# A change to a kernel

A Trainium2 kernel in raw Bass. Each change is traced through the code before it is run; then its result is given, and at the end why.

## The inputs

From the reference program:

~~~python
D_MODEL = 1024
BATCH = 1
SEQ = 256
DEPTH = 2
DEC_BATCH = 8
DEC_SEQ = 1
PAST_LEN = 2048
PAGE_SIZE = 128
N_EVEN = (DEPTH + 1) // 2
N_ODD = DEPTH // 2
MIX_A = D_MODEL // 2
MIX_B = D_MODEL - MIX_A
HG_HEAD_DIM = 128
HG_HEADS = MIX_A // HG_HEAD_DIM
GDN_HEAD_DIM = 128
GDN_HEADS = MIX_B // GDN_HEAD_DIM
GDN_CONV = 4
POOL_WINDOWS = (2, 4, 8, 16)
POOL_GROUPS = len(POOL_WINDOWS)
POOL_GROUP_DIM = D_MODEL // POOL_GROUPS
POOL_BUF = max(POOL_WINDOWS) - 1
D_FF = ((8 * D_MODEL // 3 + 127) // 128) * 128
IN_EVEN = 4 * MIX_A + 4 * MIX_B + 2 * GDN_HEADS
HG_CHUNK = 32
GDN_CHUNK = 64
EPS = 1e-6
kernel_name = 'hybrid_hgrn2_gdn_pool_decoder_step'
~~~

The reference program's inputs, by name, type and shape:

~~~text
x_prompt: float32 [1, 256, 1024]
x_sample: float32 [8, 1, 1024]
state_hgrn: float32 [1, 8, 4, 128, 128]
state_gdn: float32 [1, 8, 4, 128, 128]
state_gdn_conv: float32 [1, 8, 3, 1536]
state_pool: float32 [1, 8, 15, 1024]
hgrn_lb: float32 [1, 512]
w_in_even: float32 [1, 1024, 4104]
hgrn_norm_w: float32 [1, 128]
gdn_conv_w: float32 [1, 4, 1536]
gdn_a_log: float32 [1, 4]
gdn_dt_bias: float32 [1, 4]
gdn_norm_w: float32 [1, 128]
w_out_even: float32 [1, 1024, 1024]
pool_w_in: float32 [1, 1024, 1024]
pool_w_group: float32 [1, 4, 256, 256]
pool_scale: float32 [1, 1024]
norm_ffn1: float32 [2, 1024]
ffn1_w_gate: float32 [2, 1024, 2816]
ffn1_w_up: float32 [2, 1024, 2816]
ffn1_w_down: float32 [2, 2816, 1024]
norm_mix: float32 [2, 1024]
norm_ffn2: float32 [2, 1024]
ffn2_w_gate: float32 [2, 1024, 2816]
ffn2_w_up: float32 [2, 1024, 2816]
ffn2_w_down: float32 [2, 2816, 1024]
final_norm: float32 [1024]
~~~

## The kernel

This version passes the check below. Parts that the changes do not touch are left out, as marked.

~~~python
from contextlib import ExitStack
import numpy as np
import concourse.bass as bass
from concourse import mybir
F32 = mybir.dt.float32
F32R = mybir.dt.float32r
BF16 = mybir.dt.bfloat16
U16 = mybir.dt.uint16
ALU = mybir.AluOpType
ACT = mybir.ActivationFunctionType
P = 128
EPS = 1e-6
PROMPT, NSAMP = 256, 8
TOK = PROMPT + NSAMP
CH = PROMPT // P
D, DFF = 1024, 2816
# ... lines 17 to 19 left out
HEADS, DH = 4, 128
# ... lines 21 to 27 left out
LEVELS = 7
# ... lines 29 to 48 left out
def build(nc, A, O_):
# ... lines 50 to 56 left out
    with ctx:
# ... lines 58 to 67 left out
        ident = sb("ident", [P, P])
# ... lines 69 to 72 left out
        lvl = sb("lvl", [P, 2 * LEVELS + 1, P], BF16)
# ... lines 74 to 85 left out
        with ExitStack() as ffn_space:
            padding("a_hi_start", 8, ffn_space)
            a_hi = sb("a_hi", [P, KF, ROW], F32R, ffn_space)[:, :, 0:TOK]
            padding("a_lo_start", 0, ffn_space)
            a_lo = sb("a_lo", [P, KF, ROW], F32R, ffn_space)[:, :, 0:TOK]
            sg = sb("sg", [P, 2, TOK], on=ffn_space)
            pr = sb("pr", [P, 2, TOK], on=ffn_space)
        XH = sb("XH", [P, KD * TOK])
        XL = sb("XL", [P, KD * TOK])
        HS1, HS2 = XL[:, 0:512], XL[:, 512:1024]
        PT = sb("PT", [P, 32, TOK])
        C = sb("C", [P, CT, TOK])
        O = sb("O", [P, KD, TOK])
        DEC = sb("DEC", [P, 8, P])
        AT = sb("AT", [P, 8, P])
        qscale = sb("qscale", [P, 1])
# ... lines 102 to 126 left out
        PTf = PT[:, :, :].rearrange("p a b -> p (a b)")
        QP, KS = PTf[:, 16 * TOK:16 * TOK + 1024], PTf[:, 16 * TOK + 1024:16 * TOK + 2048]
        ATT = PTf[:, 16 * TOK + 2048:16 * TOK + 3072].rearrange("p (i n) -> p i n", n=P)
        hnf = hn[:, :, :].rearrange("p a b -> p (a b)")
        QG, TOTS = hnf[:, 0:1024], hnf[:, 1024:2048]
        HVT = PTf[:, 0:1024].rearrange("p (i n) -> p i n", n=P)
        HKT = PTf[:, 1024:2048].rearrange("p (i n) -> p i n", n=P)
        GG = sb("GG", [P, 4, TOK])
# ... lines 135 to 142 left out
        def total(l):
            off = sum(1024 >> (m + 1) for m in range(l))
            return TOTS[:, off:off + (512 >> l)]
# ... lines 146 to 148 left out
        KVH = sb("KVH", [P, 2, 32], F32R)
# ... lines 150 to 159 left out
        ps = ctx.enter_context(nc.psum_tensor("ps", [P, 8, 512], F32))
        psA = ps[:, 4:6, :].rearrange("p b (i n) -> p (b i) n", n=P)
        psC = ps[:, 0:2, :].rearrange("p b (i n) -> p (b i) n", n=P)
# ... lines 163 to 166 left out
        (hi_done, lo_done, used, silu_done, prod_done, ahi_done, alo_done, res_done,
         x_done, sq_done, ss_done, root_done, rstd_done, xwhi_done, xwlo_done,
         gate_done, sg_done, p_ready, const_done,
         pooled, dve_chain, act_chain, pool_chain) = [sem(n) for n in (
             "hi_done", "lo_done", "used", "silu_done", "prod_done", "ahi_done",
             "alo_done", "res_done", "x_done", "sq_done", "ss_done", "root_done", "rstd_done",
             "xwhi_done", "xwlo_done", "gate_done", "sg_done", "p_ready", "const_done", "pooled", "dve_chain",
             "act_chain", "pool_chain")]
        stage_sem = {}
        def st(name):
            if name not in stage_sem:
                stage_sem[name] = sem(name)
            return stage_sem[name]
        PROW = VN[:, 0:2, :].rearrange("p i n -> p (i n)")[:, 0:KD * 23]
        block = ctx.enter_context(nc.Block())
        rstd2 = rstd[:, :].unsqueeze(1).broadcast_to([P, 2, TOK])
        def group_w(half):
            return (DEC, AT)[half][:, :, :].rearrange("p a b -> p (a b)").rearrange("p (a n) -> p a n", n=256)
# ... lines 185 to 206 left out
        def span(c):
            return slice(2 * P - 1, P - 1, -1) if c else slice(0, P)
        def tiles(a, l, side):
            return a.rearrange("p h (j two r) -> p h j two r", two=2, r=1 << l)[:, :, :, side, :]
        turned = [(slice(0, P), slice(0, P)), (slice(P, PROMPT), span(1)), (slice(PROMPT, TOK), slice(PROMPT, TOK))]
# ... lines 212 to 215 left out
        def both(a, step, l, mixed=False):
            h = 1 << l
            dims = [[step, 2], [2 * h, a.shape[1] // (2 * h)], [1, h]]
            if mixed:
                dims[0], dims[1] = dims[1], dims[0]
            return bass.AP(a.tensor, a.offset, [list(a.ap[0])] + dims)
        @block.sync
        def _(sp):
# ... lines 224 to 262 left out
            for n, b in enumerate(PROJ):
                for half in range(2):
                    load(S_PROJ + 2 * n + half, half_block(w_in[0], b, half))
            for q, (n, half) in enumerate(WO):
                load(S_WOUT + q, half_block(w_out[0], n, half))
# ... lines 268 to 272 left out
            for c, half in ((0, 0), (0, 1), (1, 0)):
                sp.wait_ge(st(f"y_ok{half}"), c + 1)
                sp.dma_start(y_prompt[0, c * P:(c + 1) * P, half * 512:(half + 1) * 512],
                             PTf[:, c * D + half * 512:c * D + half * 512 + 512]).then_inc(st("y_out"), 16)
# ... lines 277 to 279 left out
        def even_scalar(act, tick, link, norm, root):
            A = nc.scalar
            def slots(lo, hi):
                for q in range(lo, hi):
                    tick(S_PROJ + q)
            def tap0(c0):
                act.wait_ge(p_ready, c0 // 2 + 2 if c0 == 8 else (2 if c0 == 4 else 4))
                for c in range(c0, c0 + 4):
                    w = C_CONV + (CONV - 1) * CT + c
                    ins = A.activation(conv_acc(c), PT[:, 16 + c, 0:PROMPT], ACT.Identity, scale=par[:, w:w + 1])
# ... lines 290 to 296 left out
            A.activation(GB[:, 6, :], GB[:, 7, :], ACT.Sigmoid).then_inc(st("gate_act"), 1)
            link(A.activation(GB[:, 1, :], GB[:, 0, :], ACT.Abs))
            link(A.activation(GB[:, 3, :], GB[:, 1, :], ACT.Exp, scale=-1.0))
# ... lines 300 to 307 left out
            for g in range(2):
                for c in range(CH):
                    A.activation(C[:, 4 * g:4 * g + 4, c * P:(c + 1) * P], conv_sums(g, c), ACT.Silu)
            A.activation(C[:, 0:8, PROMPT:TOK], C[:, 0:8, PROMPT:TOK], ACT.Silu).then_inc(st("conv_silu"), 1)
            slots(14, 15)
            act.wait_ge(st("tok_T"), 1)
            A.copy(SMALL[:, 0:32], ps[:, 6, 0:32]).then_inc(st("gb_tok"), 1)
# ... lines 315 to 319 left out
            A.copy(SMALL[:, 128:160], ps[:, 7, 32:64]).then_inc(st("bs"), 1)
# ... lines 321 to 326 left out
            A.activation(SMALL[:, 48:56], SMALL[:, 40:48], ACT.Exp, scale=-1.0).then_inc(st("ebt"), 1)
# ... lines 328 to 333 left out
            for c in range(CH):
                A.activation(C[:, 8:12, c * P:(c + 1) * P], conv_sums(2, c), ACT.Silu)
            A.activation(C[:, 8:12, PROMPT:TOK], C[:, 8:12, PROMPT:TOK], ACT.Silu).then_inc(st("conv_silu"), 1)
            def decay_state(j):
                act.wait_ge(st(f"samp_in{j if j < 6 else j - 6}"), 16 if j < 6 else 32)
                h = j % 4
                for b in range(NSAMP):
                    col = SMALL[:, 96 + 8 * h + b:97 + 8 * h + b] if j < 4 else GG[:, h, PROMPT + b:PROMPT + b + 1]
                    ins = A.activation(SV(j)[:, b, :], SV(j)[:, b, :], ACT.Identity, scale=col)
# ... lines 343 to 346 left out
                slots(22 + j, 23 + j)
            act.wait_ge(p_ready, 10)
# ... lines 349 to 365 stand in the diff
            act.wait_ge(st("samp_read"), 1)
            A.copy(READS, ps[:, 6, :]).then_inc(st("read_rows"), 1)
# ... lines 368 to 370 left out
            A.copy(HVT, psD).then_inc(st("tiles_copied"), 1)
            act.wait_ge(st("samp_vn"), 1)
            A.copy(KVH[:, 0, :].rearrange("p (h b) -> p h b", h=4), C[:, 4:8, PROMPT:TOK])
            A.copy(KVH[:, 1, :], WV[:, 0, :]).then_inc(st("kv_hi"), 1)
            slots(31, 32)
            act.wait_ge(st("kv_T"), 1)
            for h in range(HEADS):
                ins = A.activation(KM[:, h, :], ps[0:96, 6, 256:384], ACT.Identity, scale=headm[:, h:h + 1])
            ins.then_inc(st("km"), 1)
            gates = [lambda: A.activation(PT[:, 12:16, :], PT[:, 12:16, :], ACT.Sigmoid),
                     lambda: A.activation(PT[:, 28:32, :], PT[:, 28:32, :], ACT.Silu).then_inc(st("gates"), 1)]
            def read_rows(y):
                act.wait_ge(st("samp_read"), y + 2)
                A.copy(HREADS[y], ps[:, 7, 0:128]).then_inc(st("read_rows"), 1)
            for l in range(1, LEVELS):
                act.wait_ge(st("inv_x"), l)
                if l == 1:
                    act.wait_ge(st("inv"), 1)
                A.copy(X, psX).then_inc(st("inv_xc"), 1)
                if l > 1:
                    act.wait_ge(st("inv_u"), l - 1)
                    for side, bank in ((0, psV), (1, psT)):
                        if l < LEVELS - 1:
                            ins = A.copy(tiles(UP, l, side), tiles(bank, l, side))
                        else:
                            ins = A.copy(U[:, 4 * side:4 * side + 4, :], bank)
                    ins.then_inc(st("inv"), 1)
                if l == 3:
                    act.wait_ge(p_ready, 16)
                    gates[0]()
                if l == 1:
                    act.wait_ge(st("kv3"), 1)
                    A.copy(KVH[:, 0, :], SMALL[:, 192:224])
                    A.copy(KVH[:, 1, :].rearrange("p (h b) -> p h b", h=4), PT[:, 8:12, PROMPT:TOK])\
                        .then_inc(st("kv_hi"), 1)
                if l == LEVELS - 1:
                    gates[1]()
                    read_rows(1)
                    act.wait_ge(st("gates"), 1)
                    A.activation(PT[:, 12:16, :], PT[:, 12:16, :], ACT.Identity, scale=par[:, C_HGN:C_HGN + 1])
                    A.activation(PT[:, 28:32, :], PT[:, 28:32, :], ACT.Identity, scale=par[:, C_GDN:C_GDN + 1])\
                        .then_inc(st("gates"), 1)
                if l in READ:
                    decay_state(READ[l])
                if l == 4:
                    read_rows(0)
            act.wait_ge(st("s1_mm"), 1)
            A.copy(S1[:, :, :], psA[:, 0:4, :]).then_inc(st("s1"), 1)
            act.wait_ge(st("tiles_T"), 5)
            A.copy(HKT, psC).then_inc(st("tiles_copied"), 1)
            act.wait_ge(st("hs_mm"), 1)
            A.copy(HS1, ps[:, 2, :]).then_inc(st("hs1"), 1)
# ... lines 423 to 425 left out
            A.activation(hn[:, 0:4, 0:PROMPT], psC.rearrange("p (h c) t -> p h (c t)", h=4), ACT.Square)
# ... lines 427 to 430 left out
            A.activation(RN[:, 0:HALF], ps[:, 2, 0:HALF], ACT.Sqrt, bias=eps[:, 0:1], scale=1.0 / DH).then_inc(st("norm_root"), 1)
            samples_stored(act, (4, 5))
            def round_o(tiles):
                for k in tiles:
                    act.wait_ge(st("o_norm"), k + 1)
                    A.copy(x_hi[:, k, :], O[:, k, :]).then_inc(st("o_hi"), 1)
            round_o(range(2))
            act.wait_ge(st("o_mm"), 1)
            for c in range(CH):
# ... lines 440 to 443 left out
            A.activation(RN2[:, 0:HALF], ps[:, 6, 0:HALF], ACT.Sqrt, bias=eps[:, 0:1], scale=1.0 / DH).then_inc(st("norm_root"), 1)
# ... lines 445 to 463 left out
        def _(act):
            chain = [0]
            def link(ins):
                chain[0] += 1
                ins.then_inc(act_chain, 1)
                act.wait_ge(act_chain, chain[0])
            def tick(s, i=None):
# ... lines 471 to 476 left out
                nc.scalar.copy(w_hi[:, w % SPL, :], raw[:, w % RAW, :]).then_inc(hi_done, 1)
# ... lines 478 to 481 left out
            def scaled(n, d):
                out = parts(n)[0][:, d, :] if n < 6 else XH[:, d * TOK:(d + 1) * TOK]
                nc.scalar.activation(out, x[:, d, :], ACT.Identity,
                                     scale=par[:, 8 * n + d:8 * n + d + 1]).then_inc(xwhi_done, 1)
            def norm(n, tiles=range(KD)):
                if tiles[0] == 0:
                    nc.scalar.activation(seed[:, :], eps[:, 0:1], ACT.Sqrt)
                for z in tiles:
# ... lines 490 to 500 left out
            def ffn(n):
                s0, b0 = S_FFN[n], NB * n
                def silu(b, i=None):
# ... lines 504 to 506 left out
                    nc.scalar.activation(sg[:, :, :], pr[:, :, :], ACT.Silu).then_inc(silu_done, 1)
                def round_a(b, i=None):
                    act.wait_ge(prod_done, v(b + 1, i, 2))
                    f = 2 * (b - b0) if i is None else i * 4 + 2 * (b - b0)
                    nc.scalar.copy(a_hi[:, bass.ds(f, 2), :], pr[:, :, :]).then_inc(ahi_done, 1)
# ... lines 512 to 556 left out
            def quarter(s, y):
                nc.scalar.copy(w_hi[:, s, y * BLK:(y + 1) * BLK], raw[:, s, y * BLK:(y + 1) * BLK])\
# ... lines 559 to 596 left out
            for c in range(CH):
                act.wait_ge(st("y_T"), 2 * c + 1)
                nc.scalar.activation(PTf[:, c * D:c * D + 512], ps[:, 2 + 2 * c, :], ACT.Identity,
                                     scale=rinv[:, c:c + 1]).then_inc(st("y_ok0"), 1)
# ... lines 601 to 604 left out
        def even_vector(dve, tick, link, residual, weighted, root_inverse):
# ... lines 606 to 611 left out
            def slots(lo, hi):
                for q in range(lo, hi):
# ... lines 614 to 616 left out
            def tap(c0, j):
                back = CONV - 1 - j
                for c in range(c0, c0 + 4):
                    w = C_CONV + j * CT + c
                    acc = conv_acc(c)[:, back:PROMPT]
                    ins = V.scalar_tensor_tensor(acc, PT[:, 16 + c, 0:PROMPT - back], par[:, w:w + 1], acc, ALU.mult,
                                                 ALU.add)
                return ins
# ... lines 625 to 632 stand in the diff
            dve.wait_ge(st("ab_in"), 48)
            V.tensor_tensor(WAB[:, :, 0:8], WAB[:, :, 0:8], par[:, 8:16].unsqueeze(2).broadcast_to([P, KD, 8]), ALU.mult)\
                .then_inc(st("wab"), 1)
# ... lines 636 to 644 left out
            for to, tok in turned:
                ins = V.tensor_copy(GB[:, 7, to], ps[0:8, 7, tok])
# ... lines 647 to 668 left out
            dve.wait_ge(p_ready, 6)
            def wall(j):
                return par[:, C_CONV + j * CT:C_CONV + (j + 1) * CT].unsqueeze(2).broadcast_to([P, CT, NSAMP])
# ... lines 672 to 674 left out
            link(V.tensor_tensor(cs, PT[:, 16:28, PROMPT:TOK], wall(CONV - 1), ALU.mult))
# ... lines 676 to 684 left out
            for y in range(2):
                ins = V.tensor_tensor(SMALL[0:8, 256 + 32 * y:288 + 32 * y].rearrange("p (h b) -> p h b", h=4),
                                      GB[:, 5 + y, PROMPT:TOK].unsqueeze(1).broadcast_to([8, 4, NSAMP]),
                                      ident[0:8, 4 * y:4 * y + 4].unsqueeze(2).broadcast_to([8, 4, NSAMP]), ALU.mult)
# ... lines 689 to 726 left out
            def by_chunk(a):
                return a[:, :, :].rearrange("p (c h) n -> p c h n", c=CH)
            def masks(a):
                return a[:, :, :].unsqueeze(2).broadcast_to([P, CH, 4, P])
# ... lines 731 to 748 left out
            smp = slice(PROMPT, TOK)
# ... lines 750 to 764 left out
            def kv_parts(y, keys, values):
# ... lines 766 to 768 left out
                hi = KVH[:, :, :].bitcast(F32)
                k3, v3 = KV3[:, 0], KV3[:, 1]
                V.tensor_copy(k3[:, 0:2, :], hi[:, 0, :].unsqueeze(1).broadcast_to([P, 2, 32]))
                V.tensor_copy(v3[:, 0:3:2, :], hi[:, 1, :].unsqueeze(1).broadcast_to([P, 2, 32]))
                V.tensor_tensor(hb(k3[:, 2, :]), keys, hb(hi[:, 0, :]), ALU.subtract)
                V.tensor_tensor(hb(v3[:, 1, :]), values, hb(hi[:, 1, :]), ALU.subtract).then_inc(st("kv3"), 1)
            def kv_rows(y):
# ... lines 776 to 778 left out
                if y:
                    V.tensor_tensor(KM[:, :, :], ps[0:96, 7, 256:384].unsqueeze(1).broadcast_to([96, HEADS, P]),
                                    headm[:, :].unsqueeze(2).broadcast_to([96, HEADS, P]), ALU.mult)
                V.tensor_tensor(VM[:, :, :], ps[0:96, 7, 384:512].unsqueeze(1).broadcast_to([96, NSAMP, P]),
                                diagm[:, :].unsqueeze(2).broadcast_to([96, NSAMP, P]), ALU.mult)\
                    .then_inc(st("kv_rows"), 1)
            idb = ident[:, :].unsqueeze(1).broadcast_to([P, 8, P])
            def mask(m, n=4):
                return lvl[:, m, :].bitcast(U16).unsqueeze(1).broadcast_to([P, n, P])
            def halves(m, l, side, n=4):
                return half_cols(lvl[:, m, :].bitcast(U16), l, side).unsqueeze(1).broadcast_to([P, n, P >> (l + 1), 1 << l])
            def parts_of(bank, l):
                v = bank.rearrange("p h (c j r) -> p h c j r", c=CH, r=1 << l)
                return v[:, :, 0], v[:, :, 1]
            def merge(a, l, bank):
                c0, c1 = parts_of(bank, l)
# ... lines 795 to 803 stand in the diff
            link(V.tensor_copy(UP, idb[:, 0:4, :]))
            slots(27, 28)
            dve.wait_ge(st("gdn_in"), 1)
            for side, m in ((0, LEVELS), (1, 0)):
                ins = V.copy_predicated(tiles(UP, 1, side), halves(m, 1, side), tiles(AT[:, 0:4, :], 1, side))
# ... lines 809 to 811 left out
            V.copy_predicated(T[:, 4:8, :], mask(LEVELS), psX)
            V.copy_predicated(T[:, 0:4, :], mask(0), psX).then_inc(st("inv_tc"), 1)
            slots(29, 30)
# ... lines 815 to 822 stand in the diff
            for z in range(2):
                for bh in range(2):
                    ins = V.tensor_copy(HQ4[:, :, z, bh, :, 2 * z + bh], hq[:, :, z, bh, :])
# ... lines 826 to 833 left out
            V.memset(ATT[:, :, :], 0.0).then_inc(st("hg_merge"), 1)
            dve.wait_ge(st("read_T"), 1)
            V.tensor_copy(hbb(hb(rdq)), rd[:, :, :, :, 0])
# ... lines 837 to 857 stand in the diff
                dve.wait_ge(st("samp_dec"), j + 1)
                dve.wait_ge(st("samp_outer"), j + 1)
                V.tensor_tensor(SV(j), SV(j), psD, ALU.add).then_inc(st("samp_new"), 1)
            kv_rows(0)
# ... lines 862 to 867 stand in the diff
                elif r == LEVELS - 1:
                    dve.wait_ge(st("inv"), r)
                    V.copy_predicated(tiles(U[:, 4:8, :], r, 1), halves(r, r, 1), tiles(psT, r, 1))
                    V.copy_predicated(tiles(U[:, 0:4, :], r, 0), halves(LEVELS + r, r, 0), tiles(psT, r, 0))\
                        .then_inc(st("inv"), 1)
                if r == LEVELS:
                    dve.wait_ge(st("tiles_T"), 4)
                    read_columns(1)
                    V.tensor_tensor(KT[:, :, :], psA, SMALL[:, 80:88].unsqueeze(2).broadcast_to([P, 8, P]), ALU.mult)\
                        .then_inc(st("kt"), 1)
                    dve.wait_ge(st("vn_mm"), 1)
                    V.tensor_tensor(VN[:, 0:4, :], psB[:, 0:4, :], beta[:, 0:4].unsqueeze(2).broadcast_to([P, 4, P]),
                                    ALU.mult).then_inc(st("vn"), 1)
                dve.wait_ge(st("hg_att"), r + 1)
                if r == 0:
# ... lines 883 to 891 stand in the diff
                new_state(r)
                if r == 1:
                    kv_parts(1, hb(SMALL[:, 192:224]), PT[:, 8:12, smp])
# ... lines 895 to 902 left out
            dve.wait_ge(st("qk4"), 4)
            V.tensor_tensor(WV[:, 2, :], ps[:, 7, 128:160], vn, ALU.mult)
# ... lines 905 to 911 stand in the diff
            link(V.tensor_tensor(VN[:, 4:8, :], psA[:, 4:8, :],
                                 SMALL[:, 52:56].unsqueeze(2).broadcast_to([P, 4, P]), ALU.mult))
            V.tensor_tensor(VT[:, 4:8, :], VT[:, 4:8, :], VN[:, 4:8, :], ALU.subtract).then_inc(st("rhs1"), 1)
            dve.wait_ge(st("s1"), 1)
            V.tensor_tensor(S2[:, :, :], S1[:, :, :], SMALL[:, 68:72].unsqueeze(2).broadcast_to([P, 4, P]), ALU.mult)
            dve.wait_ge(st("hs1"), 1)
            dve.wait_ge(st("hg_tot"), 1)
            link(V.tensor_tensor(hs2v, hs1v, totc, ALU.mult))
            dve.wait_ge(st("vn_mm"), 2)
            dve.wait_ge(st("rhs1"), 1)
            V.tensor_tensor(VN[:, 4:8, :], psB[:, 0:4, :], beta[:, 4:8].unsqueeze(2).broadcast_to([P, 4, P]), ALU.mult)\
                .then_inc(st("vn"), 1)
            dve.wait_ge(st("hs_mm"), 2)
            V.tensor_tensor(HS2, HS2, ps[:, 3, :], ALU.add).then_inc(st("hs2"), 1)
            dve.wait_ge(st("gates"), 2)
            dve.wait_ge(st("norm_sq"), 2)
            V.tensor_tensor(O[:, 0:4, 0:PROMPT], psC.rearrange("p (h c) t -> p h (c t)", h=4),
                            PT[:, 12:16, 0:PROMPT], ALU.mult)
            V.tensor_tensor(O[:, 0:4, smp], O[:, 0:4, smp], PT[:, 12:16, smp], ALU.mult).then_inc(st("o_gated"), 1)
# ... lines 931 to 956 left out
            for c in range(CH):
                V.tensor_tensor(O[:, 4:8, c * P:(c + 1) * P], psA[:, 4 * c:4 * c + 4, :], PT[:, 28:32, c * P:(c + 1) * P],
                                ALU.mult)
            V.tensor_tensor(O[:, 4:8, smp], O[:, 4:8, smp], PT[:, 28:32, smp], ALU.mult).then_inc(st("o_gated"), 1)
# ... lines 961 to 982 left out
        def odd_vector(dve, tick, link, residual, root_inverse):
# ... lines 984 to 994 left out
            V.tensor_tensor(SMALL[:, 64:128].rearrange("p (g n) -> p g n", g=4), ps[:, 1, 0:64].rearrange("p (g n) -> p g n", g=4),
                            cnt[:, :, 15:16].broadcast_to([P, 4, 16]), ALU.mult).then_inc(st("hist_sums"), 1)
            end = PAD + PROMPT
            for m, gi in enumerate(GROUPS):
                pair, w = slice(2 * gi, 2 * gi + 2), WINDOWS[gi]
                dve.wait_ge(used, S_PIN + 2 * m + 2)
                z = (2 * m + 2) % 8
                V.tensor_tensor(up[:, pair, PAD:], ps[:, z:z + 2, 0:TOK], rstd2, ALU.mult).then_inc(st("pool_u"), 1)
# ... lines 1003 to 1006 left out
                for step in range(gi + 1):
                    back = 1 << step
                    lo = 2 * back - 1
# ... lines 1010 to 1032 left out
        def _(dve):
            chain = [0]
            def link(ins):
                chain[0] += 1
                ins.then_inc(dve_chain, 1)
                dve.wait_ge(dve_chain, chain[0])
# ... lines 1039 to 1056 left out
            def weighted(n, z):
                dve.wait_ge(xwhi_done, 8 * n + z + 1)
                d = tile_of(n, z)
                hi, lo = parts(n)
# ... lines 1061 to 1067 left out
            def ffn(n):
# ... lines 1069 to 1076 left out
                def factor(b, i=None):
                    dve.wait_ge(silu_done, v(b + 1, i, 2))
                    nc.vector.tensor_tensor(sg[:, :, :], sg[:, :, :], rstd2, ALU.mult).then_inc(sg_done, 1)
# ... lines 1080 to 1194 left out
            nc.vector.tensor_tensor(PTf[:, 2 * D:2 * D + KD * NSAMP].rearrange("p (k b) -> p k b", k=KD),
                                    XH[:, :].rearrange("p (k t) -> p k t", k=KD)[:, :, PROMPT:TOK],
                                    rsam[:, :].unsqueeze(1).broadcast_to([P, KD, NSAMP]), ALU.mult).then_inc(st("y_ok1"), 1)
        def even_tensor(pe, mm, three, blk_slot, first_slots, xw_slot):
            tr = nc.tensor.transpose
# ... lines 1200 to 1202 left out
            def slots(lo, hi):
                for q in range(lo, hi):
# ... lines 1205 to 1207 left out
                    elif n >= 2 and q % 2 == 0:
                        pe.wait_ge(p_ready, n - 1)
# ... lines 1210 to 1256 left out
            for y, t0 in ((0, 4), (1, 0)):
                if y:
                    pe.wait_ge(st("qk_n"), 1)
                for h in range(4):
                    rows = slice(32 * h, 32 * h + 32)
                    for i in range(2):
                        one = 32 * h + 4 * t0 + 8 * i
                        ins = mm(ps[:, 4 + h, i * HALF:(i + 1) * HALF], ident[rows, one:one + 1].broadcast_to([32, P]),
# ... lines 1265 to 1279 left out
            for i, (c, h) in enumerate(ch):
                ins = tr(psB[:, i, :], C[:, 8 + h, c * P:(c + 1) * P], ident[:, :])
# ... lines 1282 to 1284 left out
            for i in range(8):
                ins = tr(psA[:, i, :], AT[:, i, :], ident[:, :])
# ... lines 1287 to 1291 left out
            def kv_rows(y):
# ... lines 1293 to 1295 left out
                for z in range(2):
                    ins = tr(ps[0:96, 7 if y or z else 6, 256 + 128 * z:384 + 128 * z], KV3[:, z].rearrange("p a b -> p (a b)"),
                             ident[:, :])
# ... lines 1299 to 1313 left out
            for h in range(4):
                ins = tr(ps[:, 6, h * P:(h + 1) * P], READS[:, h * P:(h + 1) * P], ident[:, :])
            ins.then_inc(st("read_T"), 1)
            slots(30, 31)
            pe.wait_ge(p_ready, 15)
            for i, (h, c) in enumerate(hc):
                ins = tr(psD[:, i, :], PT[:, 8 + h, c * P:(c + 1) * P], ident[:, :])
# ... lines 1321 to 1323 left out
            def read_back(y):
                pe.wait_ge(st("read_rows"), y + 2)
                tr(ps[:, 7, 256 + y * P:256 + (y + 1) * P], HREADS[y], ident[:, :]).then_inc(st("read_T"), 1)
            for r in range(LEVELS + 1):
                inverse = 1 <= r < LEVELS
                if r == 1:
                    pe.wait_ge(p_ready, 16)
                if inverse:
                    pe.wait_ge(st("inv_tc"), r)
                    for h in range(4):
                        ins = mm(psX[:, h, :], AT[:, h, :], both(T[:, 4 + h, :], (1 << r) - 512, r), start=True, stop=True)
                    ins.then_inc(st("inv_x"), 1)
                if 2 <= r < LEVELS:
                    for c, bank in ((1, psV), (0, psT)):
                        for h in range(4):
                            ins = tr(bank[:, h, :], T[:, 4 * (1 - c) + h, :], ident[:, :])
                    ins.then_inc(st("inv_u"), 1)
                if r == LEVELS:
                    pe.wait_ge(st("inv"), LEVELS)
                    for i, (c, h) in enumerate(ch):
                        ins = tr(psA[:, i, :], C[:, 4 + h, c * P:(c + 1) * P], ident[:, :])
# ... lines 1345 to 1348 left out
                    ins.then_inc(st("vn_mm"), 1)
                if r == 0:
                    pe.wait_ge(st("hg_q"), 1)
                    pe.wait_ge(st("tiles_copied"), 2)
                else:
                    pe.wait_ge(st("hg_merge"), r + 1)
# ... lines 1355 to 1365 stand in the diff
                    for h in range(4):
                        if r < LEVELS - 1:
                            ins = mm(psT[:, h, :], UP[:, h, :], X[:, h, :], start=True, stop=True)
                        else:
# ... lines 1370 to 1376 stand in the diff
                    key_query(1)
                    kv_rows(1)
# ... lines 1379 to 1400 left out
                ins = mm(psA[:, h, :], KT[:, h, :], VN[:, h, :], start=True, stop=True)
            ins.then_inc(st("s1_mm"), 1)
# ... lines 1403 to 1409 stand in the diff
                ins = mm(psA[:, 4 + h, :], C[:, 4 + h, P:2 * P], S1[:, h, :], start=True, stop=True)
            ins.then_inc(st("s1_mm"), 1)
            pe.wait_ge(st("tiles_copied"), 3)
            pe.wait_ge(st("samp_new"), 8)
            for y in range(2):
                for h in range(4):
                    ins = mm(ps[:, 2 + y, h * P:(h + 1) * P], HKT[:, 2 * h + y, :], HVT[:, 2 * h + y, :], start=True,
# ... lines 1417 to 1420 left out
                ins = mm(psB[:, h, :], U[:, h, :], VT[:, 4 + h, :], start=True, stop=True)
            ins.then_inc(st("vn_mm"), 1)
# ... lines 1423 to 1432 stand in the diff
                for i in range(2):
                    for h in range(4):
# ... lines 1435 to 1437 left out
            def factors(y, f):
                pe.wait_ge(st("norm_r"), y + 2)
                for h in range(4):
                    rows = slice(32 * h, 32 * h + 32)
                    for i in range(2):
                        row = 32 * h + 8 * i
                        ins = mm(ps[:, 4 * y + h, i * HALF:(i + 1) * HALF], ident[rows, row:row + 1].broadcast_to([32, P]),
# ... lines 1445 to 1463 left out
            for q, (n, half) in enumerate(WO):
# ... lines 1465 to 1468 left out
                for k4 in range(4):
                    k = 4 * half + k4
                    if (q, k4) == (0, 1):
                        mean_squares(1, 6)
                    if (q, k4) == (1, 2):
# ... lines 1474 to 1477 left out
                    for j in range(2):
                        ins = three(ps[:, 2 * n + j, 0:TOK], s, k4 * BLK + j * P, x_hi[:, k, :], x_lo[:, k, :],
                                    k == 0, k == KD - 1)
                ins.then_inc(used, 1)
        def odd_tensor(pe, mm, three, first_slots, xw_slot):
            tr = nc.tensor.transpose
# ... lines 1484 to 1509 left out
        def _(pe):
            mm = nc.tensor.matmul
            def three(out, s, c0, hi, lo, first, last):
                wh = w_hi[:, s % SPL, c0:c0 + P]
                wl = w_lo[:, s % SPL, c0:c0 + P]
                out, hi, lo = out[:, ::-1], hi[:, ::-1], lo[:, ::-1]
                mm(out, wh, hi, start=first, stop=False)
                mm(out, wh, lo, start=False, stop=False)
                return mm(out, wl, hi, start=False, stop=last)
            def blk_slot(s, half, banks, i=None, k_wait=None, hi=x_hi, lo=x_lo, order=range(KD)):
# ... lines 1520 to 1651 left out
        def _(pool):
            G = nc.gpsimd
            n_chain = [0]
            def link(ins):
                n_chain[0] += 1
                ins.then_inc(pool_chain, 1)
                pool.wait_ge(pool_chain, n_chain[0])
            link(G.memset(ident[:, :], 0.0))
            G.affine_select(out=ident[:, :], in_=ident[:, :], compare_op=ALU.not_equal, fill=1.0, base=0,
# ... lines 1661 to 1684 left out
            G.memset(lvl[:, 0:2 * LEVELS, :], 0.0)
            link(G.tensor_copy(lvl[:, 2 * LEVELS, :], ident[:, :]))
            for l in range(LEVELS):
# ... lines 1688 to 1690 left out
                for m, side, lo, hi in ((l, 1, 0, h - 1), (LEVELS + l, 0, h, 2 * h - 1)):
                    part = lvl[:, m, :].rearrange("p (j two r) -> p j two r", two=2, r=h)[:, :, side, :]
                    link(G.memset(part, 1.0))
                    link(G.affine_select(out=part, in_=part, compare_op=ALU.is_ge, fill=0.0, base=-lo,
                                         pattern=pat, channel_multiplier=1))
                    link(G.affine_select(out=part, in_=part, compare_op=ALU.is_ge, fill=0.0, base=hi,
                                         pattern=neg, channel_multiplier=-1))
            link(G.memset(qscale[:, :], 1.0))
            for h in range(4):
                ins = G.memset(qscale[32 * h:32 * h + 16, :], DH ** -0.5)
# ... lines 1701 to 1736 left out
            pool.wait_ge(p_ready, 6)
            G.tensor_copy(CROW.rearrange("p (c r) -> p c r", c=CT), PT[:, 16:16 + CT, PROMPT - 3:TOK]).then_inc(st("crow"), 1)
            pool.wait_ge(st("crow"), 1)
            pool.dma_start(conv_p[:, :], CROW).then_inc(st("conv_rows_out"), 16)
            pool.wait_ge(st("hg_g"), 1)
# ... lines 1742 to 1749 stand in the diff
                ins = G.tensor_tensor(out, *sides, ALU.mult)
                if l < LEVELS - 1:
                    link(ins)
# ... lines 1753 to 1764 left out
            pool.dma_start(hg_p[0, 0].rearrange("h k v -> k h v"), HS2.rearrange("p (h n) -> p h n", h=4))\
# ... lines 1766 to 1770 left out
            for half in range(2):
                pool.wait_ge(used, S_FFN[2] + 10 + 12 * half)
                pool.dma_start(group_w(half), pool_grp[0, 2 * half:2 * half + 2]
# ... lines 1774 to 1791 left out
_OUTS = [(1, PROMPT, D), (P, KD * NSAMP), (1, 1, HEADS, DH, DH), (1, 1, HEADS, DH, DH), (P, CT * (CONV - 1 + NSAMP)),
         (P, KD * (PBUF + NSAMP)), (1, NSAMP, HEADS, DH, DH), (1, NSAMP, HEADS, DH, DH), (1, NSAMP, CONV - 2, 3 * MIX),
# ... lines 1794 to 1826 left out
    arrays, ins, outs = {}, [], []
# ... lines 1828 to 1836 left out
~~~

## The check

Each version is built for the chip and then run in the instruction-level simulator with its race detector on. The run must end, and the outputs must be finite and agree with the reference within bounds. A version can fail by a data race, a semaphore race, a deadlock, NaN or inf, wrong values, a read of memory that it has not written, or a refusal by the build. The simulator fills memory that was never written with NaN and refuses most reads of bytes that still belong to an earlier tile. The race detector takes semaphore waits and drains, with what follows from them, as order. Queue order serves between TensorE's matmuls and transposes, except in the row-tile case below; on another engine it does not order a compute instruction's write after an earlier compute instruction's read, whatever the distance. It also counts as data races, when nothing orders them, two engines on one PSUM bank and 32-partition quadrant, reads included; two matmuls from different row tiles of one tiling mode into one bank and quadrant; and two Pool instructions in which different Q7 cores both read or both write the same 16 partitions, the cores being counted from each operand's start partition. A wait on an engine's compute instruction covers its earlier compute instructions. Most reads of SBUF or PSUM bytes last written under another tensor's name are refused, padding included.

## Change 1, to the kernel above

~~~diff
--- before.py
+++ after.py
@@ -349,17 +349,20 @@
             act.wait_ge(st("conv"), 2)
             act.wait_ge(st("crow"), 1)
             qa, fa = PT[:, 0:4, :], PT[:, 4:8, :]
-            qpv = QP.rearrange("p (h t) -> p h t", h=4)
-            ksv = KS.rearrange("p (h t) -> p h t", h=4)
-            A.activation(GG[:, :, :], fa, ACT.Sigmoid).then_inc(st("hg_g"), 1)
-            A.activation(ksv, fa[:, :, 0:PROMPT], ACT.Sigmoid, scale=-1.0)
+            qpv, ksv = [a.rearrange("p (c h t) -> p c h t", c=CH, h=4) for a in (QP, KS)]
+            for to, tok in turned:
+                ins = A.activation(GG[:, :, to], fa[:, :, tok], ACT.Sigmoid)
+            ins.then_inc(st("hg_g"), 1)
+            for c in range(CH):
+                A.activation(ksv[:, c], fa[:, :, span(c)], ACT.Sigmoid, scale=-1.0)
             A.activation(SMALL[:, 192:224].rearrange("p (h b) -> p h b", h=4), fa[:, :, PROMPT:TOK],
                          ACT.Sigmoid, scale=-1.0)
             slots(26, 27)
             act.wait_ge(st("tiles_T"), 1)
             A.copy(VT[:, :, :], psB).then_inc(st("tiles_copied"), 1)
             slots(27, 28)
-            A.activation(qpv, qa[:, :, 0:PROMPT], ACT.Silu)
+            for c in range(CH):
+                A.activation(qpv[:, c], qa[:, :, span(c)], ACT.Silu)
             A.activation(SMALL[:, 224:256].rearrange("p (h b) -> p h b", h=4), qa[:, :, PROMPT:TOK],
                          ACT.Silu).then_inc(st("hg_in"), 1)
             slots(28, 30)
@@ -625,8 +628,9 @@
             def evac(n):
                 dve.wait_ge(used, S_PROJ + 2 * n + 2)
                 b, z = PROJ[n], proj_bank(n)
-                V.tensor_tensor(PT[:, 2 * b:2 * b + 2, :], ps[:, z:z + 2, 0:TOK], rstd2, ALU.mult)\
-                    .then_inc(p_ready, 1)
+                for to, tok in turned if b in (4, 5) else [(slice(0, TOK), slice(0, TOK))]:
+                    ins = V.tensor_tensor(PT[:, 2 * b:2 * b + 2, to], ps[:, z:z + 2, tok], rstd2[:, :, tok], ALU.mult)
+                ins.then_inc(p_ready, 1)
             slots(0, 2)
             root_inverse(1)
             evacuate(0)
@@ -795,9 +799,7 @@
                 V.copy_predicated(tiles(a[:, 4:8, :], l, 0), halves(LEVELS + l, l, 0), c0)
                 return V.copy_predicated(tiles(a[:, 0:4, :], l, 1), halves(l, l, 1), c1)
             def merge_att(l):
-                return V.copy_predicated(tiles(ATT, l, 1),
-                                         halves(l, l, 1, 8),
-                                         tiles(psC, l, 1))
+                return merge(ATT, l, psC[:, 0:4, :])
             dve.wait_ge(st("conv_rows_out"), 16)
             V.tensor_copy(T[:, :, :], idb)
             slots(26, 27)
@@ -815,8 +817,8 @@
             dve.wait_ge(st("hg_in"), 1)
             link(V.tensor_scalar(SMALL[:, 224:256], SMALL[:, 224:256], DH ** -0.5, None, ALU.mult))
             V.tensor_tensor(WV[:, 3, :], SMALL[:, 192:224], SMALL[:, 224:256], ALU.mult).then_inc(st("samp_kq"), 1)
-            link(V.scalar_tensor_tensor(QG.rearrange("p (h t) -> p h t", h=4), QP.rearrange("p (h t) -> p h t", h=4),
-                                        DH ** -0.5, GG[:, :, 0:PROMPT], ALU.mult, ALU.mult))
+            link(V.scalar_tensor_tensor(*[a.rearrange("p (c h t) -> p c h t", c=CH, h=4) for a in (QG, QP)], DH ** -0.5,
+                                        GG[:, :, 0:PROMPT].rearrange("p h (c t) -> p c h t", c=CH), ALU.mult, ALU.mult))
             V.tensor_scalar(QP, QP, DH ** -0.5, None, ALU.mult).then_inc(st("hg_q"), 1)
             dve.wait_ge(st("qk_zero"), 2)
             hq = SMALL[:, 224:256].rearrange("p (y z bh bl) -> p y z bh bl", y=2, z=2, bh=2)
@@ -837,21 +839,18 @@
             link(V.tensor_tensor(hbb(hb(tmp2)), hbb(C[:, 8:12, smp]), rd[:, :, :, :, 1], ALU.subtract))
             V.tensor_tensor(vn, tmp2, SMALL[:, 128:160], ALU.mult).then_inc(st("samp_vn"), 1)
             kv_parts(0, C[:, 4:8, smp], hb(vn))
-            g = GG[:, :, 0:PROMPT]
             def level_update(l):
                 half = 1 << l
-                n = 1024 // (2 * half)
+                n = 512 // half
                 if l == 0:
-                    gv = g.rearrange("p h (j two) -> p h j two", two=2)
-                    lb, rb = gv[:, :, :, 0], gv[:, :, :, 1]
-                    q4 = QG.rearrange("p (h j two) -> p h j two", h=4, two=2)[:, :, :, 1]
-                    k4 = KS.rearrange("p (h j two) -> p h j two", h=4, two=2)[:, :, :, 0]
+                    k4, q4 = [bass.AP(a.tensor, a.offset + y, [list(a.ap[0]), [512 + 1 - 2 * y, 2], [P, 4], [2, P // 2]])
+                              for y, a in ((0, KS), (1, QG))]
+                    lb, rb = [bass.AP(GG, GG[:, :, :].offset + y, [list(GG[:, :, :].ap[0]), [P + 1 - 2 * y, 2], [TOK, 4], [2, P // 2]])
+                              for y in (0, 1)]
                 else:
-                    tv = total(l - 1).rearrange("p (j two) -> p j two", two=2)
-                    q4 = QG.rearrange("p (j two r) -> p j two r", two=2, r=half)[:, :, 1, :]
-                    k4 = KS.rearrange("p (j two r) -> p j two r", two=2, r=half)[:, :, 0, :]
-                    lb = tv[:, :, 0].unsqueeze(2).broadcast_to([P, n, half])
-                    rb = tv[:, :, 1].unsqueeze(2).broadcast_to([P, n, half])
+                    k4, q4 = both(KS[:, 0:512], 512 + half, l), both(QG[:, half:half + 512], 512 - half, l)
+                    lb, rb = [bass.AP(t.tensor, t.offset + y, [list(t.ap[0]), [n + 1 - 2 * y, 2], [2, n // 2], [0, half]])
+                              for y, t in ((0, total(l - 1)), (1, total(l - 1)))]
                 V.tensor_tensor(k4, k4, rb, ALU.mult).then_inc(st("hg_k"), 1)
                 V.tensor_tensor(q4, q4, lb, ALU.mult).then_inc(st("hg_lvl"), 1)
             def new_state(j):
@@ -862,6 +861,10 @@
             evacuate(15)
             for r in range(LEVELS + 1):
                 if 1 <= r < LEVELS:
+                    dve.wait_ge(st("hg_lvl"), r - 1)
+                    dve.wait_ge(st("hg_merge"), r + 1)
+                    dve.wait_ge(st("hg_att"), r + 1)
+                    merge_att(r - 1).then_inc(st("hg_merge"), 1)
                     dve.wait_ge(st("inv_t"), r)
                 if 1 <= r < LEVELS - 1:
                     merge(T, r, psT).then_inc(st("inv_tc"), 1)
@@ -883,9 +886,10 @@
                     dve.wait_ge(st("hg_merge"), 1)
                     V.copy_predicated(ATT[:, :, :], mask(2 * LEVELS, 8), psC).then_inc(st("hg_merge"), 1)
                 else:
-                    dve.wait_ge(st("hg_lvl"), r - 1)
-                    dve.wait_ge(st("hg_merge"), r + 1)
-                    merge_att(r - 1).then_inc(st("hg_merge"), 1)
+                    if r == LEVELS:
+                        dve.wait_ge(st("hg_lvl"), r - 1)
+                        dve.wait_ge(st("hg_merge"), r + 1)
+                        merge_att(r - 1).then_inc(st("hg_merge"), 1)
                     if r == 2:
                         dve.wait_ge(st("hg_tot"), 1)
                     level_update(r - 1)
@@ -905,7 +909,7 @@
             link(V.tensor_tensor(hb(WV[:, 4, :]), hb(ps[:, 7, 160:192]), PT[:, 8:12, smp], ALU.mult))
             V.tensor_tensor(O[:, 4:8, smp], hb(rdq), hb(WV[:, 2, :]), ALU.add).then_inc(st("so"), 1)
             V.tensor_tensor(O[:, 0:4, smp], hb(SMALL[:, 256:288]), hb(WV[:, 4, :]), ALU.add).then_inc(st("so"), 1)
-            totc = total(LEVELS - 1).rearrange("p (h c) -> p h c", h=4)[:, :, 1:2].broadcast_to([P, 4, P])
+            totc = total(LEVELS - 1)[:, 4:8].unsqueeze(2).broadcast_to([P, 4, P])
             hs1v, hs2v = [a.rearrange("p (h n) -> p h n", h=4) for a in (HS1, HS2)]
             dve.wait_ge(st("s1_mm"), 2)
             dve.wait_ge(st("ebt"), 1)
@@ -1355,11 +1359,16 @@
                     if r > 1:
                         pe.wait_ge(st("hg_lvl"), r - 1)
                 def attention(lo, hi):
-                    for i in range(lo, hi):
-                        ins = mm(psC[:, i, :], KS[:, i * P:(i + 1) * P], (QG if r else QP)[:, i * P:(i + 1) * P], start=True,
-                                 stop=True)
+                    for h in range(lo, hi):
+                        one, two = slice(h * P, (h + 1) * P), slice((4 + h) * P, (5 + h) * P)
+                        if r:
+                            ins = mm(psC[:, h, :], both(KS[:, one], 512 + (1 << (r - 1)), r - 1, True),
+                                     both(QG[:, two], (1 << (r - 1)) - 512, r - 1), start=True, stop=True)
+                        else:
+                            mm(psC[:, h, :], KS[:, one], QP[:, one], start=True, stop=True)
+                            ins = mm(psC[:, 4 + h, :], KS[:, two], QP[:, two], start=True, stop=True)
                     return ins
-                attention(0, 4)
+                attention(0, 4).then_inc(st("hg_att"), 1)
                 if inverse:
                     pe.wait_ge(st("inv_xc"), r)
                     pe.wait_ge(st("inv"), r)
@@ -1370,7 +1379,6 @@
                             ins = mm(psT[:, h, :], X[:, h, :], both(U[:, h, :], 512 + (1 << r), r, True), start=True,
                                      stop=True)
                     ins.then_inc(st("inv_t"), 1)
-                attention(4, 8).then_inc(st("hg_att"), 1)
                 if r == 5:
                     read_back(0)
                 if r == 2:
@@ -1403,7 +1411,7 @@
             pe.wait_ge(st("hg_k"), LEVELS)
             pe.wait_ge(st("hg_merge"), LEVELS + 2)
             for i in range(8):
-                ins = tr(psC[:, i, :], KS[:, i * P:(i + 1) * P], ident[:, :])
+                ins = tr(psC[:, i, :], KS[:, (4 * (i % 2) + i // 2) * P:(4 * (i % 2) + i // 2 + 1) * P], ident[:, :])
             ins.then_inc(st("tiles_T"), 1)
             pe.wait_ge(st("s1"), 1)
             for h in range(4):
@@ -1423,10 +1431,10 @@
             pe.wait_ge(st("hs1"), 1)
             pe.wait_ge(st("hg_lvl"), LEVELS)
             for h in range(4):
-                mm(psC[:, 2 * h, :], HVT[:, 2 * h, :], ATT[:, 2 * h, :], start=True, stop=True)
-                q1 = QG[:, (2 * h + 1) * P:(2 * h + 2) * P]
+                mm(psC[:, 2 * h, :], HVT[:, 2 * h, :], ATT[:, h, :], start=True, stop=True)
+                q1 = QG[:, (4 + h) * P:(5 + h) * P][:, ::-1]
                 mm(psC[:, 2 * h + 1, :], HS1[:, h * P:(h + 1) * P], q1, start=True, stop=False)
-                ins = mm(psC[:, 2 * h + 1, :], HVT[:, 2 * h + 1, :], ATT[:, 2 * h + 1, :], start=False, stop=True)
+                ins = mm(psC[:, 2 * h + 1, :], HVT[:, 2 * h + 1, :], ATT[:, 4 + h, ::-1], start=False, stop=True)
             ins.then_inc(st("ho_mm"), 1)
             def mean_squares(y, bank):
                 pe.wait_ge(st("norm_sq"), y + 2)
@@ -1742,8 +1750,8 @@
             for l in range(LEVELS):
                 out = total(l)
                 if l == 0:
-                    gv = GG[:, :, 0:PROMPT].rearrange("p h (j two) -> p h j two", two=2)
-                    out, sides = out.rearrange("p (h j) -> p h j", h=4), (gv[:, :, :, 0], gv[:, :, :, 1])
+                    gv = GG[:, :, 0:PROMPT].rearrange("p h (c j two) -> p c h j two", c=CH, two=2)
+                    out, sides = out.rearrange("p (c h j) -> p c h j", c=CH, h=4), (gv[:, :, :, :, 0], gv[:, :, :, :, 1])
                 else:
                     tv = total(l - 1).rearrange("p (j two) -> p j two", two=2)
                     sides = (tv[:, :, 0], tv[:, :, 1])
~~~

### Trace

1. Hunks in order.
- Scalar: KS and QP become chunk-major, and GG, KS and QP have chunk 1 reversed; `hg_g` moves to the third GG write.
- Vector `evac`: blocks 4 and 5 (PT tiles 8 to 11) are written in three `turned` pieces.
- `merge_att` becomes `merge(ATT, l, psC[:, 0:4, :])`.
- The QG product gets a c, h, t view.
- `level_update` gets signed two-chunk patterns.
- For r = 1..6 the merge moves ahead of `inv_t`; r = 7 keeps it late.
- `totc` becomes columns 4:8.
- PE: `attention` uses one matmul per head for r > 0; `hg_att` moves before the inverse work; the KS transposes, the final QG/ATT reads and Pool's level-0 totals are reindexed.

2. Does every GG, KS and QP byte get written? `span(1)` is 255..128 and `span(0)` is 0..127. GG receives 0..127, then 128..255 from reversed tokens, then 256..263 unchanged. KS and QP each receive 2 x 4 x 128 = 1024 columns. DVE waits for `hg_in`, which follows them on Activation. Pool waits for `hg_g`, now on the last GG write, which covers the earlier two. Sample columns keep their positions.

3. Are the values turned the same way? Blocks 4 and 5 are PT tiles 8 to 11. `psD[:, i, :]` transposes `PT[:, 8 + h, c * P...]` into HVT, so HVT chunk 1 has reversed token rows. Sample uses read `PT[:, 8:12, smp]`, copied in natural order. The three pieces cover 264 columns, and `p_ready` is on the last. That agrees with reversed KS.

4. Level 0 by hand. k4 starts at 0 with chunk step 513: even positions in chunk 0, odd in chunk 1. In reversed chunk 1 the odd position is the earlier token, so keys are right. q4 starts at 1 with chunk step 511: odd, then even. `rb` starts at GG+1, step 127: odd, then even, the later gates for keys. `lb` starts at 0, step 129: even, then odd, the earlier gates for queries. All shapes are [P,2,4,64].

5. Level 1: half = 2, n = 256, and `total(0)` has 512 entries, 256 per chunk. `lb` is at 0 and 257, `rb` at 1 and 256. k4 begins at 0 and 514, q4 at 2 and 512. Counts are [2,128,2] on every side. Level 6: half = 64, n = 8, `total(5)` has 16 entries; k4 begins at 0 and 576, q4 at 64 and 512, counts [2,4,64]. The end of k4 is 576 + 384 + 63 = 1023, inside KS. `total(6)` has 8 entries in c, h order, so `[:, 4:8]` is chunk 1. Pool's `p (c h j)` output supplies that order, and contiguous pairing never crosses a head.

6. Are rows and columns of the joint attention right? At r = 1 the stationary pattern is [2,64],[513,2],[1,1]: even rows are chunk 0 keys, odd rows chunk 1 keys. The moving pattern starts in chunk 1 at side 0, then steps -511 to chunk 0 side 1. The output has 64 chunk 1 query columns, then 64 chunk 0 ones. `parts_of` names these c0 and c1; `merge` sends c0 to ATT[4:8] side 0 with mask LEVELS+l and c1 to ATT[0:4] side 1 with mask l. Pool builds mask l over rows 0..h-1 and mask LEVELS+l over rows h..2h-1, exactly the matching key rows. Cross-chunk products are masked away. At r = 7 the patterns have j = 1, half = 64 and still cover 128 by 128. For h = 3 at r = 1 the last key is 384 + 513 + 126 = 1023.

7. Which updates has r seen? PE at r waits `hg_lvl` for r-1, so levels 0..r-2 are applied: the same recurrence. r = 0 fills eight psC tiles from KS and QP, and the diagonal mask reads all eight. Later merges read only bank 0.

8. Can the moved merge wait for ever? ATT's memset makes `hg_merge` 1, r = 0 makes it 2. DVE at r = 1 waits for 2 and for `hg_att` 2. PE reaches attention(1) after `inv_tc` 1 and `hg_merge` 2, both already supplied. It raises `hg_att` before waiting for `inv_xc` or `inv`, so DVE does not wait on the inverse. At r = 4 DVE needs `hg_lvl` 3 and `hg_merge` 5, supplied in r = 3. After r = 7 the count is 9 = `LEVELS + 2`, which PE requires.

9. Does the early `hg_att` expose a race? Attention(r+1) writes bank 0 only after `hg_merge` r+2, hence after the merge read bank 0. `level_update(r-1)` still waits for `hg_att` r+1, which covers all four matmuls reading KS and QG. The removed later signal also covered the psT matmuls, but DVE waits for `inv_t` r for every r = 1..6 separately. During the merge PE may write psT. Its bank is in left-out lines; psC is banks 0 and 1 by its printed view, and attention left psC[4:8] at r = 0 unread until DVE's diagonal copy while psT follows only at r = 1. No printed line puts psT on bank 0.

10. Final products. Transposes use tile 4*(i%2)+i//2: i = 1 gives tile 4, chunk 1 head 0, matching HKT[2h+c]. For chunk 1, `ATT[:, 4 + h, ::-1]` restores query order while its key rows stay reversed like HVT. `q1` is reversed too, so both sums into psC[2h+1] share natural order. The accumulation starts with start=True and follows with False in the same tile; the next head's start clears bits only after this group is closed.

11. Operand legality. The new tensor_tensor operands have three free dims, as the Trainium skill's page "DVE: scalar operands, raw-bit mode, write accounting and state across instructions" describes for the three-pattern layout. The scalar_tensor_tensor for QG reads GG with steps 128, 264, 1, which do not merge: three free dims together with an immediate, where before it had two. The same page says that the three 3-D layout has no immediate; it does not give the layout of this instruction. That question stays open; no printed line shows such a use passing. Negative chunk steps match the existing `both(T...)`. Mask and data shapes for l = 0 are [P,4,64,1].

12. Weighing: order, counts, reversal and masks all agree. The riskiest new access is the early merge of psC bank 0, closed by `dve.wait_ge(st("hg_att"), r + 1)` before it and PE's `hg_merge` wait after it. What remains is a possible build refusal of the three-dim QG product. The forecast is a pass, with refusal as the main alternative.

Verdict before the run: it passes the check (chance of passing: 70 in 100).

### Result

The version was refused by the build.

~~~text
AssertionError: scalar_tensor_tensor: in1 lowers to [[1056, 128], [128, 2], [264, 4], [1, 128]], which has 3 free dimensions of more than one element; the compiler back end takes at most two besides the partition dimension (contiguous dimensions merge: slice or rearrange the operand so that they do, or issue one scalar_tensor_tensor per outer index) (the compiler back end: "ScalarTensorTensor instruction requires 2D or 3D inputs")
  line 1842, in kernel: build(nc, ins, outs)
  line 1036, in build: @block.vector
  line 1182, in _: even_vector(dve, tick, link, residual, weighted, root_inverse)
  line 820, in even_vector: link(V.scalar_tensor_tensor(*[a.rearrange("p (c h t) -> p c h t", c=CH, h=4) for a in (QG, QP)], DH ** -0.5,
~~~

## Trying a fix

Step 11 left this open. `in1` is the GG view: its steps 128, 264 and 1 leave three free dimensions, one over the limit of two, because of the added chunk dimension. The repair here is one `scalar_tensor_tensor` per chunk, with `link` on the last; no other printed use has this slip.

~~~diff
--- before.py
+++ after.py
@@ -818,6 +818,8 @@
             link(V.tensor_scalar(SMALL[:, 224:256], SMALL[:, 224:256], DH ** -0.5, None, ALU.mult))
             V.tensor_tensor(WV[:, 3, :], SMALL[:, 192:224], SMALL[:, 224:256], ALU.mult).then_inc(st("samp_kq"), 1)
-            link(V.scalar_tensor_tensor(*[a.rearrange("p (c h t) -> p c h t", c=CH, h=4) for a in (QG, QP)], DH ** -0.5,
-                                        GG[:, :, 0:PROMPT].rearrange("p h (c t) -> p c h t", c=CH), ALU.mult, ALU.mult))
+            for c in range(CH):
+                qgc, qpc = [a[:, 512 * c:512 * c + 512].rearrange("p (h t) -> p h t", h=4) for a in (QG, QP)]
+                ins = V.scalar_tensor_tensor(qgc, qpc, DH ** -0.5, GG[:, :, c * P:(c + 1) * P], ALU.mult, ALU.mult)
+            link(ins)
             V.tensor_scalar(QP, QP, DH ** -0.5, None, ALU.mult).then_inc(st("hg_q"), 1)
             dve.wait_ge(st("qk_zero"), 2)
~~~

Each product now covers [P,4,128]: GG keeps steps 264 and 1, and the QG and QP slices are contiguous. Together they write all 1024 columns. `link` waits on the second product, which covers the first, before QP is scaled in place; the chain grows by one as before. The remaining risk is a fault that the early refusal hid, in the later signed patterns or the moved merge. The traced counts and masks agree, so a pass is likelier. Chance of passing: 77 in 100.

The patched version was refused by the build.

~~~text
AssertionError: matmul: the stationary operand (lhsT) lowers to [[8448, 128], [2, 64], [513, 2]], which must be a [K, M] pattern with exactly one free dimension (got 3 dims including the partition dim); slice or rearrange lhsT so its free dims merge (the compiler back end: "RHS AP can only have one free dimension")
  line 1519, in build: @block.tensor
  line 1630, in _: even_tensor(pe, mm, three, blk_slot, first_slots, xw_slot)
  line 1373, in even_tensor: attention(0, 4).then_inc(st("hg_att"), 1)
  line 1367, in attention: ins = mm(psC[:, h, :], both(KS[:, one], 512 + (1 << (r - 1)), r - 1, True),
~~~

### A second try, on top of the first

The first fault is gone: the build now gets past `even_vector` and stops in `even_tensor`, at a fault that it hid. The stationary operand lowers to free dims [2, 64] and [513, 2], where exactly one is allowed. At r = 1, `both(KS[:, one], 512 + (1 << (r - 1)), r - 1, True)` alternates chunk 0 and chunk 1 keys with steps 513 then -511, so no single step covers it. The printed passing uses of `both` are moving operands. A repair needs one contiguous key tile per matmul while keeping the 128 columns per head that `merge` reads. Chunk 1 keys times its 64 side 0 queries fill columns 0:64; chunk 0 keys times its 64 side 1 queries fill 64:128. The masks already choose the matching key rows, so neither layout nor merges change.

~~~diff
--- before.py
+++ after.py
@@ -1365,6 +1365,7 @@
                         one, two = slice(h * P, (h + 1) * P), slice((4 + h) * P, (5 + h) * P)
                         if r:
-                            ins = mm(psC[:, h, :], both(KS[:, one], 512 + (1 << (r - 1)), r - 1, True),
-                                     both(QG[:, two], (1 << (r - 1)) - 512, r - 1), start=True, stop=True)
+                            for side, part in ((0, two), (1, one)):
+                                query = QG[:, part].rearrange("p (j two r) -> p j two r", two=2, r=1 << (r - 1))[:, :, side, :]
+                                ins = mm(psC[:, h, side * 64:(side + 1) * 64], KS[:, part], query, start=True, stop=True)
                         else:
                             mm(psC[:, h, :], KS[:, one], QP[:, one], start=True, stop=True)
~~~

Each stationary operand is now one contiguous run of 128 keys, and each moving one has 64 queries. Per head the two outputs fill disjoint halves of one psC tile, each a closed group, so a later start clears no open sum. `hg_att` rides on the eighth matmul and covers the others; its count is unchanged. Rows of the other side are computed but masked. What remains is PE's later changed operands and Pool's level-0 view, not yet built, and values or races in the run, so a pass is favoured. Chance of passing: 75 in 100.

The patched version passed the check.

The pass confirms that both build refusals are gone and that the layout, masks, Pool view and early merge run clean together in the simulator; the patched version was not run on a chip, and no hunk was tested alone. The patch cures the fault and adds no wait. The second try said that a repair needs a contiguous key tile; the build's message asks only for one free dim, which may have another step, and contiguous tiles are one way to meet it. It gives up one part of the change: the single joint matmul per head for r > 0 becomes two, each with 64 query columns.

## Why change 1 failed

The first rule is the build's: `scalar_tensor_tensor` takes at most two free dims of more than one element besides the partition dim. Before the change `GG[:, :, 0:PROMPT]` had just two, [264, 4] and [1, 256], because the tokens of both chunks formed one run per head. Now 128 x 1 is not 264 and 4 x 264 is not 128, so nothing merges.

The second rule is also the build's: a matmul's stationary operand must have exactly one free dim. The earlier `KS[:, i * P:(i + 1) * P]` had one. The joint form gathered keys of two chunks into one operand, and a moving operand of that shape, as in `both(T[:, 4 + h, :], (1 << r) - 512, r)`, passes, so it gave no support for a stationary one. Contiguous key tiles suffice because the rows of the unwanted side are dropped by `merge`: mask `LEVELS + l` keeps rows h..2h-1 for the chunk 1 queries, and mask `l` keeps rows 0..h-1 for those of chunk 0.

On a chip. The build refuses this version, so no program exists and nothing reaches a chip.

The trace in hindsight. Step 11 found the right DVE operand and counted its free dims, then left the question open, and step 12 forecast a pass over it. By the page of the Trainium skill that step 11 cites, the layout with three 3-D patterns carries no immediate. This instruction has three tensor operands plus `DH ** -0.5`, so it cannot use that layout, and a smaller budget was likely. The use in `tap` has a single free dim in each tensor operand and gave no support for three.

The second refusal was missed altogether. Step 6 wrote out the stationary pattern, [2,64],[513,2],[1,1], and used it to check which keys land on which rows, but asked nothing about its legality. Step 11 took up the DVE operands and compared the negative steps with `both(T...)`, a moving operand. Step 12 then named the QG product as the one remaining risk of refusal.

The counts in steps 4, 5 and 8 hold, and the patched version passed with the early merge and the moved `hg_att` in place.

To carry over. When a relayout adds a chunk dim to an operand, write its steps and counts after merging and hold them against that operand's own limit: at most two free dims of more than one element in `scalar_tensor_tensor`, even where `tensor_tensor` accepts the same view, and exactly one in a matmul's stationary operand, even where the moving one may have more.
